# A change to a kernel

A Trainium2 kernel in raw Bass. Each change is traced through the code before it is run; then its result is given, and at the end why.

## The inputs

From the reference program:

~~~python
D_MODEL = 1024
BATCH = 1
SEQ = 512
DEPTH = 2
DEC_BATCH = 1
DEC_SEQ = 64
PAST_LEN = 1024
CHUNK = 64
N_A = DEPTH // 2
N_B = DEPTH - N_A
GROUP = 16
N_GROUPS = D_MODEL // GROUP
P_STATE = 64
HEAD_DIM = 64
V_DIM = 2 * HEAD_DIM
N_HEADS = D_MODEL // V_DIM
D_FF = ((8 * D_MODEL // 3 + 127) // 128) * 128
ROPE_THETA = 10000.0
Q_BLOCK = 128
ALPHA = (2 * DEPTH) ** 0.25
BETA = (8 * DEPTH) ** -0.25
LN_EPS = 1e-5
RMS_EPS = 1e-5
kernel_name = 'yoco_s5_diffattn_streaming_step'
~~~

The reference program's inputs, by name, type and shape:

~~~text
x_prompt: float32 [1, 512, 1024]
x_sample: float32 [1, 64, 1024]
cache_k: float32 [1, 1024, 8, 2, 64]
cache_v: float32 [1, 1024, 8, 128]
state_ssm_re: float32 [1, 1, 64, 64]
state_ssm_im: float32 [1, 1, 64, 64]
ln_g: float32 [2, 3, 1024]
ln_b: float32 [2, 3, 1024]
ffn_w_in: float32 [2, 2, 1024, 5632]
ffn_w_out: float32 [2, 2, 2816, 1024]
ssm_a_re: float32 [1, 64, 64]
ssm_a_im: float32 [1, 64, 64]
ssm_log_dt: float32 [1, 64]
ssm_b_re: float32 [1, 64, 64, 16]
ssm_b_im: float32 [1, 64, 64, 16]
ssm_c_re: float32 [1, 64, 16, 64]
ssm_c_im: float32 [1, 64, 16, 64]
ssm_d: float32 [1, 1024]
ssm_w_glu: float32 [1, 1024, 2048]
attn_w_q: float32 [1, 1024, 1024]
attn_w_kv: float32 [1024, 2048]
attn_lam: float32 [1, 4, 64]
attn_subln_g: float32 [1, 128]
attn_w_o: float32 [1, 1024, 1024]
~~~

## The kernel

This version passes the check below. Parts that the changes do not touch are left out, as marked.

~~~python
import math
from contextlib import ExitStack
import numpy as np
import concourse.bass as bass
from concourse import mybir
F32 = mybir.dt.float32
F32R = mybir.dt.float32r
I32 = mybir.dt.int32
ALU = mybir.AluOpType
ACT = mybir.ActivationFunctionType
AX = mybir.AxisListType
P = 128
D = 1024
DT = D // P
SEQ, DEC, PAST = 512, 64, 1024
T = SEQ + DEC
DEPTH = 2
FF = ((8 * D // 3 + 127) // 128) * 128
FT = FF // P
CHUNK = 64
HD, NH = 64, 8
GROUPS, GC, PS = 64, 16, 64
NPAIR = GROUPS // 2
ALPHA = (2 * DEPTH) ** 0.25
LN_EPS = RMS_EPS = 1e-5
SCALE = HD ** -0.5
TT = [(i * P, min(P, T - i * P)) for i in range(5)]
CS = (slice(0, 2 * P), slice(2 * P, T))
NT = (2 * P, T - 2 * P)
# ... lines 30 to 32 left out
GB = 16
NGRP = (NT[0] // (BLK * GB), NT[1] // (BLK * GB))
NBLK = (NT[0] // BLK, NT[1] // BLK)
# ... lines 36 to 39 left out
FIRST, ROWS = {}, []
# ... lines 41 to 72 left out
X_IN, X_GELU, X_LN1, X_LN2, X_LN3, X_ATT, X_LN4 = (8 * i for i in range(7))
# ... lines 74 to 86 left out
def wait(eng, sem, value):
    if value > 0:
        eng.wait_ge(sem, value)
# ... lines 90 to 99 left out
    for _ in range(steps):
# ... lines 101 to 110 left out
def idle(steps):
    for _ in range(steps):
        yield
# ... lines 114 to 116 left out
def finish(beside):
    if beside is not None:
        for _ in beside:
            pass
def build(nc, x_prompt, x_sample, cache_k, cache_v, state_re, state_im, ln_g, ln_b, w_in, w_out,
# ... lines 122 to 125 left out
    with ctx:
        def sem(name):
            return ctx.enter_context(nc.semaphore(name))
        start = (nc.sbuf_base + 31) // 32 * 32
        room = nc.sbuf_usable_end - start - 64
        ctx.enter_context(nc.sbuf_tensor("slab", [P, room], mybir.dt.uint8))
        class Map:
            def __init__(self, at):
                self.at = at
            def __call__(self, name, shape, dt=F32):
                size = 4 * int(np.prod(shape[1:]))
                t = nc.alloc_sbuf_tensor_at(name, shape, dt, offset=self.at)
                self.at += (size + 31) // 32 * 32
                assert self.at <= start + room, (name, self.at - start, room)
                return t
        keep = Map(start)
        r = keep("r", [P, DT, T])
        x_at = keep.at
        xh = [keep(f"xh{h}", [P, DT, NT[h]], F32R) for h in range(2)]
        xl_at = keep.at
        xl = [keep(f"xl{h}", [P, DT, NT[h]], F32R) for h in range(2)]
        x_end = keep.at
# ... lines 148 to 152 left out
        ident = keep("ident", [P, P])
        vec = keep("vec", [P, P])
        small = keep("small", [P, 16])
# ... lines 156 to 161 left out
        ln_end = keep.at
        sil = keep("sil", [P, NMAX])
        hf = keep("hf", [P, NMAX])
        h_at = keep.at
# ... lines 166 to 197 left out
        xtok += [gm(f"xtok{i}", [P, D]) for i in TILES_OF[1]]
        sm = Map(s5_at)
# ... lines 200 to 207 left out
        sa = [nc.alloc_sbuf_tensor_at(f"sa{h}", [P, 4 * NT[h]], F32,
                                      offset=x_at + 4 * DT * (h * NT[0]) + 16 * NT[h]) for h in range(2)]
        sb2 = [nc.alloc_sbuf_tensor_at(f"sb{h}", [P, 4 * NT[h]], F32,
                                       offset=xl_at + 4 * DT * (h * NT[0]) + 16 * NT[h]) for h in range(2)]
# ... lines 212 to 218 stand in the diff
        vT = vm("vT", [P, NH, T])
        vm = Map(km.at - 4 * NH * T)
        ktok = [vm(f"ktok{s}", [P, D]) for s in range(2)]
# ... lines 222 to 228 stand in the diff
        ov = [cm(f"ov{s}", [DEC, P]) for s in range(2)]
        otok = Map(h_at)("otok", [P, 5, D])
# ... lines 231 to 251 stand in the diff
        ps = ctx.enter_context(nc.psum_tensor("tile_ps", [P, PSS, 512], F32))
        misc = ctx.enter_context(nc.psum_tensor("misc", [P, 4, 512], F32))
        mflat = misc[:].rearrange("p b n -> p (b n)")
        scr_w = nc.dram_tensor("scr_w", [DT, P, 2 * 4 * P], F32).ap()
# ... lines 256 to 264 left out
        xh_ready = [sem(f"xh_ready{h}") for h in range(2)]
        x_ready = [sem(f"x_ready{h}") for h in range(2)]
# ... lines 267 to 295 left out
        def link(eng, ins):
            steps[0] += 1
            ins.then_inc(step_, 1)
            eng.wait_ge(step_, steps[0])
# ... lines 300 to 316 left out
        def sp_plain(sp, key, view, count, after=None):
# ... lines 318 to 326 left out
        def act_hi(act, n):
            if n < N_TILES:
# ... lines 329 to 331 left out
                nc.scalar.copy(wh[n % WS][:, 0:k, :], raw[n % RAWS][:, 0:k, :]).then_inc(w_hi, 1)
        def dve_lo(dve, n):
            if n < N_TILES:
                k = ROWS[n]
                dve.wait_ge(w_hi, n + 1)
                nc.vector.tensor_tensor(wl[n % WS][:, 0:k, :], raw[n % RAWS][:, 0:k, :],
                                        wh[n % WS][:, 0:k, :].bitcast(F32), ALU.subtract).then_inc(w_lo, 1)
# ... lines 339 to 341 left out
        def pe_tile(pe, n, h, hi, lo, ready=None, have=0):
# ... lines 343 to 345 left out
            for kk in range(ROWS[n]):
                if ready is not None:
                    pe.wait_ge(ready, have + kk + 1)
                xa, xb = hi[:, kk, 0:NT[h]], lo[:, kk, 0:NT[h]]
                nc.tensor.matmul(o, wh[w][:, kk, :], xa, start=kk == 0, stop=False)
                nc.tensor.matmul(o, wh[w][:, kk, :], xb, start=False, stop=False)
                mm = nc.tensor.matmul(o, wl[w][:, kk, :], xa, start=False, stop=kk == ROWS[n] - 1)
            mm.then_inc(tile_done, 1)
        def bank(n, h):
            return ps[:, n % PSS, 0:NT[h]]
        def pe_plain(pe, key, h, count, have, beside=None):
            for i in range(count):
                pe_tile(pe, FIRST[key] + i, h, xh[h], xl[h], None if i else x_ready[h], have)
                step(beside)
        def pe_in(pe, f, h, p, beside=None):
# ... lines 361 to 363 left out
        def pe_out(pe, f, h, p, beside=None):
# ... lines 365 to 367 left out
        def act_in(act, f, h, p, beside=None):
            N = NT[h]
            for i in range(PARTS[p]):
# ... lines 371 to 378 left out
                nc.scalar.copy(hh[:, i, 0:N], hf[:, 0:N]).then_inc(hh_ready, 1)
                step(beside)
        def act_out(act, f, h, p, beside=None):
            act_prepare(act, ("out", f, h, p), DT, beside)
        def act_prepare(act, key, count, beside):
            for i in range(count):
                act_hi(act, FIRST[key] + i + WS)
                step(beside)
        def dve_in(dve, f, h, p, beside=None):
# ... lines 388 to 399 left out
        def dve_out(dve, f, h, p, beside=None):
            dve_add(dve, ("out", f, h, p), h, 1.0 if p else ALPHA, beside)
        def dve_add(dve, key, h, alpha, beside=None):
            for d in range(DT):
                n = FIRST[key] + d
                dve.wait_ge(tile_done, n + 1)
                nc.vector.scalar_tensor_tensor(out=r[:, d, CS[h]], in0=r[:, d, CS[h]], scalar=alpha, in1=bank(n, h),
                                               op0=ALU.mult, op1=ALU.add).then_inc(drained[n % PSS], 1)
                dve_lo(dve, n + WS)
                step(beside)
# ... lines 410 to 419 left out
        def pool_in(pool, f, h, p, beside=None):
# ... lines 421 to 429 left out
        def pool_out(pool, f, h, p, beside=None):
# ... lines 431 to 458 left out
            def square(d):
                act.wait_ge(ln_cent, 8 * e + d + 1)
                if d > 2:
                    act.wait_ge(ln_zq, 7 * e + max(1, d - 3))
                nc.scalar.activation(sq[d % 3][:, 0:N], r[:, d, CS[h]], ACT.Square).then_inc(ln_sq, 1)
# ... lines 464 to 716 left out
        def v_cmul(dve, orr, oi, ar, ai, br, bi, t0, t1, by=1):
# ... lines 718 to 968 left out
        INPUTS = 4
# ... lines 970 to 1151 left out
        def pool_s5(pool, h):
            at = 0
            for grp in range(2):
                yield from idle(outputs_at(h, grp) + 11 - at)
                at = outputs_at(h, grp) + 13
# ... lines 1157 to 1163 left out
        def pe_s5(pe, h):
            n = NBLK[h]
            yield from idle(INPUTS)
            for dt in range(DT):
# ... lines 1168 to 1177 left out
                for ri in range(2):
                    for q in range(4):
                        mm = nc.tensor.matmul(misc[:, 2 * s + ri, q * n:(q + 1) * n], wt2[s][:, ri, q, :],
# ... lines 1181 to 1183 left out
            at = INPUTS + 2 * DT
            for grp in range(2):
                yield from idle(outputs_at(h, grp) - at)
                at = outputs_at(h, grp) + 4
# ... lines 1188 to 1192 left out
                for d in range(4):
                    pe.wait_ge(s_bl[d], 32 * (2 * h + grp + 1))
                    for q in range(4):
# ... lines 1196 to 1198 left out
                        for ri in range(2):
                            mm = nc.tensor.matmul(o.rearrange("p (g i) -> p g i", i=GB), cp2[d][:, ri, q, :],
# ... lines 1201 to 1205 left out
            if h:
# ... lines 1207 to 1209 left out
                for k in range(4):
                    nc.tensor.transpose(misc[0:NPAIR, 0, k * P:(k + 1) * P], hlast[:, k % 2, k // 2, :],
                                        ident[:]).then_inc(s_st, 1)
            yield
        def act_glu(act, h, beside=None):
            for d in range(DT):
# ... lines 1216 to 1218 left out
                nc.scalar.activation(sil[:, 0:NT[h]], bank(n, h), ACT.Sigmoid).then_inc(drained[n % PSS], 1)
# ... lines 1220 to 1223 left out
        def dve_glu(dve, h, beside=None):
# ... lines 1225 to 1241 left out
        def pool_glu(pool, h, beside=None):
# ... lines 1243 to 1248 left out
        s_rope = sem("heads_rotated")
# ... lines 1250 to 1254 left out
        def act_rope(act, key, h, done, beside=None):
            for j in range(NH):
                n = FIRST[key] + j
                act.wait_ge(tile_done, n + 1)
                wait(act, s_rope, done + j)
                for a, b in ((0, 32), (32, 0), (64, 96), (96, 64)):
                    nc.scalar.copy(sil[a:a + 32, 0:NT[h]], ps[b:b + 32, n % PSS, 0:NT[h]]).then_inc(s_swap, 1)
                act_hi(act, n + WS)
                step(beside)
        def dve_rope(dve, key, h, done, dst, beside=None):
            N = NT[h]
            dve.wait_ge(s_cs, 32)
            for j in range(NH):
# ... lines 1268 to 1271 left out
                nc.vector.tensor_tensor(sil[:, 0:N], sil[:, 0:N], sinT[:, CS[h]], ALU.mult).then_inc(s_rot, 1)
                dve.wait_ge(drained[n % PSS], n // PSS + 1)
                dve.wait_ge(s_rot, done + j + 1)
                nc.vector.tensor_tensor(dst[:, j, CS[h]], hf[:, 0:N], sil[:, 0:N], ALU.add).then_inc(s_rope, 1)
                dve_lo(dve, n + WS)
                dve.wait_ge(s_rope, done + j + 1)
                step(beside)
        def act_v(act, h, beside=None):
            for j in range(NH):
                n = FIRST["kv", h] + NH + j
                act.wait_ge(tile_done, n + 1)
                nc.scalar.copy(vT[:, j, CS[h]], bank(n, h)).then_inc(drained[n % PSS], 1)
                act_hi(act, n + WS)
                step(beside)
        def dve_v(dve, h, beside=None):
# ... lines 1287 to 1289 left out
        def pe_kv_rows(pe):
            for i, (t0, n) in enumerate(TT):
                wait(pe, s_kc, i)
                if i == 0:
                    pe.wait_ge(s_rope, 2 * NH)
                for j in range(NH):
                    mm = nc.tensor.transpose(mflat[0:n, j * P:(j + 1) * P], kT[:, j, t0:t0 + n], ident[:])
                mm.then_inc(s_kvt, 1)
# ... lines 1298 to 1302 left out
                for j in range(NH):
                    mm = nc.tensor.transpose(mflat[0:n, 1024 + j * P:1024 + (j + 1) * P], vT[:, j, t0:t0 + n],
                                             ident[:])
                mm.then_inc(s_kvt, 1)
                yield from idle(3)
        def act_kv_rows(act):
            for i, (t0, n) in enumerate(TT):
# ... lines 1310 to 1312 left out
                nc.scalar.copy(ktok[i % 2][0:n, :], mflat[0:n, 0:1024]).then_inc(s_kc, 1)
# ... lines 1314 to 1322 left out
        def dve_kv_rows(dve):
            nc.vector.memset(vtok[DEC:P, 4, :], 0.0)
            for i, (t0, n) in enumerate(TT):
                yield from idle(2)
                dve.wait_ge(s_kvt, 2 * i + 2)
                nc.vector.tensor_copy(vtok[0:n, i, :], mflat[0:n, 1024:2048]).then_inc(s_vc, 1)
                yield from idle(2)
        ITEMS = 4 * NH
        psb = ps[:].rearrange("p (b m) n -> p b m n", b=2)
        s_qs = sem("queries_staged")
        s_sc = sem("scores")
        s_max = sem("maxima")
        s_exp = sem("exponentials")
# ... lines 1336 to 1338 left out
        s_o = sem("pv_done")
        s_oe = sem("o_copied")
        s_zq = sem("qs_cleared")
        v_mx = sem("v_stats")
        z_qs = sem("sample_queries_staged")
        z_kt = sem("cached_k_transposed")
        z_ktc = sem("cached_k_copied")
        z_sc = sem("sample_scores")
        z_own = sem("sample_own_scores")
# ... lines 1348 to 1357 left out
        z_fin = sem("sample_heads")
        s_sq = sem("squared_outputs")
        s_nq = sem("squared_norms")
        s_ck = [sem(f"cached_k_loaded{s}") for s in range(2)]
# ... lines 1362 to 1379 stand in the diff
            for b in range(2):
# ... lines 1381 to 1386 stand in the diff
                wait(pool, s_sc, it - 1)
# ... lines 1388 to 1409 stand in the diff
            if it == 0:
                pe.wait_ge(s_kc, 5)
                pe.wait_ge(s_vc, 5)
            pe.wait_ge(s_qs, 2 * it + 2)
            if 2 <= it < 4:
                for n in range(FIRST["o", 0] - PSS + 2 * b, FIRST["o", 0] - PSS + 2 * b + 2):
                    pe.wait_ge(drained[n % PSS], n // PSS + 1)
            wait(pe, s_exp, 2 * it - 2)
            kn = (i + 1) * P
            for m in range(2):
                o = bank_pair(it)[:, m]
                nc.tensor.matmul(o[:, 0:kn], qs[b][:, m, :], head(kT, h, slice(0, kn)), start=True, stop=False)
                mm = nc.tensor.matmul(o[:, kn - CHUNK:kn], mask_q, mask_k, start=False, stop=True)
            mm.then_inc(s_sc, 1)
        def pe_attn_start(pe):
            yield from idle(4)
            for it in range(2):
                pe_scores(pe, it)
                yield
        def dve_attn_start(dve):
# ... lines 1430 to 1433 left out
            dve_combine(dve, 0)
# ... lines 1435 to 1440 left out
        def pe_attn(pe):
            def transposes(i, h, b, it):
                pe.wait_ge(s_pr, it + 1)
                wait(pe, s_ptc, it - 1)
                for kt in range(i + 1):
                    mm = nc.tensor.transpose(misc[:, b, kt * P:(kt + 1) * P], ex[b][:, 0, kt * P:(kt + 1) * P],
                                             ident[:])
                mm.then_inc(s_pt, 1)
            def output(i, h, b, it):
                pe.wait_ge(s_ptc, it + 1)
                if it < 2:
                    pe.wait_ge(s_exp, 4)
                wait(pe, s_oe, it - 1)
                for kt in range(i + 1):
# ... lines 1455 to 1473 stand in the diff
                pe.wait_ge(z_ktc, h + 1)
                wait(pe, z_ptc, 2 * (h - 1))
                for c in range(2):
                    mm = nc.tensor.matmul(psb[:, b, c, :], qd[b][:, :], kTc[b][:, c * 512:(c + 1) * 512],
# ... lines 1478 to 1490 stand in the diff
                for kt in range(PAST // P):
                    nc.tensor.transpose(psb[:, b].rearrange("p c n -> p (c n)")[:, kt * P:(kt + 1) * P],
                                        exS[b][:, kt * P:(kt + 1) * P], ident[:])
                nc.tensor.transpose(misc[0:DEC, 2 + b, P:2 * P], exS[b][:, PAST:PAST + DEC], ident[:]).then_inc(z_pt, 1)
                if h + 1 < NH:
                    scores_own(h + 1, 1 - b)
                if h + 2 < NH:
                    cached(h + 2, b)
                pe.wait_ge(z_ptc, 2 * h + 2)
                pe.wait_ge(s_cv[b], 16 * (h // 2 + 1))
                for kt in range(PAST // P):
                    nc.tensor.matmul(misc[:, 2 + b, 2 * P:3 * P], pTS[b][:, kt * P:(kt + 1) * P],
                                     cv[b][:, kt, :], start=kt == 0, stop=False, skip_group_check=True)
                nc.tensor.matmul(misc[:, 2 + b, 2 * P:3 * P], pTS[b][0:DEC, PAST:PAST + P], vhead(4, h, DEC),
# ... lines 1505 to 1525 stand in the diff
            V.tensor_scalar(st[:, 2:4], st[:, 0:2], -SCALE, None, ALU.mult).then_inc(s_max, 1)
# ... lines 1527 to 1533 stand in the diff
            dve.wait_ge(v_rc, 2 * it + 1)
            V.scalar_tensor_tensor(out=st[:, 8:9], in0=st[:, 4:5], scalar=small[:, 1:2], in1=st[:, 7:8],
                                   op0=ALU.mult, op1=ALU.mult).then_inc(v_rc, 1)
# ... lines 1537 to 1553 stand in the diff
                V.reduce_max(st[:, 0:1], psb[:, b].rearrange("p c n -> p (c n)"), axis=AX.X).then_inc(z_big, 1)
            def shift_s(h, b):
                st = stz[:, b]
                dve.wait_ge(z_own, h + 1)
                V.reduce_max(st[:, 1:2], misc[:, 2 + b, 0:DEC], axis=AX.X).then_inc(z_st, 1)
                dve.wait_ge(z_big, h + 1)
                dve.wait_ge(z_st, 2 * h + 1)
                V.tensor_tensor(st[:, 2:3], st[:, 0:1], st[:, 1:2], ALU.max).then_inc(z_st, 1)
                dve.wait_ge(z_st, 2 * h + 2)
                V.tensor_scalar(st[:, 3:4], st[:, 2:3], -SCALE, None, ALU.mult).then_inc(z_max, 1)
            def weights(h, b):
                st = stz[:, b]
                dve.wait_ge(z_exp, 2 * h + 2)
                V.tensor_tensor(st[:, 4:5], st[:, 4:5], st[:, 5:6], ALU.add).then_inc(z_sum, 1)
                dve.wait_ge(z_sum, 2 * h + 1)
                V.reciprocal(st[:, 7:8], st[:, 4:5]).then_inc(z_sum, 1)
                dve.wait_ge(z_sum, 2 * h + 2)
                V.tensor_tensor(st[:, 6:7], st[:, 7:8], small[:, 4:5], ALU.mult).then_inc(z_w, 1)
            def finish(h, b):
                dve.wait_ge(z_ov, h + 1)
# ... lines 1574 to 1621 stand in the diff
            act.wait_ge(s_max, it + 1)
# ... lines 1623 to 1641 stand in the diff
                wait(act, z_pt, h - 1)
                A.activation(exS[b][:, 0:PAST], psb[:, b].rearrange("p c n -> p (c n)"), ACT.Exp, scale=SCALE,
                             bias=st[:, 3:4], accum_out=st[:, 4:5]).then_inc(z_exp, 1)
                A.activation(exS[b][:, PAST:PAST + DEC], misc[:, 2 + b, 0:DEC], ACT.Exp, scale=SCALE,
                             bias=st[:, 3:4], accum_out=st[:, 5:6]).then_inc(z_exp, 1)
            exps_s(0, 0)
            for h in range(NH):
# ... lines 1649 to 1651 left out
                A.copy(pTS[b][:, 0:PAST], psb[:, b].rearrange("p c n -> p (c n)")).then_inc(z_ptc, 1)
                A.copy(pTS[b][0:DEC, PAST:PAST + P], misc[0:DEC, 2 + b, P:2 * P]).then_inc(z_ptc, 1)
                if h + 1 < NH:
                    exps_s(h + 1, 1 - b)
                act.wait_ge(z_o, h + 1)
                act.wait_ge(z_w, h + 1)
# ... lines 1658 to 1686 stand in the diff
                if h < NH:
                    wait(sp, z_kt, h - 1)
                    sp.dma_start(ck[h % 2][:], cache_k[0].rearrange("(a p) h m d -> p a h (m d)", p=P)[:, :, h]
                                 ).then_inc(s_ck[h % 2], 16)
# ... lines 1691 to 1699 left out
        def y_psum(i):
            n = TT[i][1]
            pair = {2: ps[0:n, 0:2], 3: ps[0:n, 2:4]}.get(i, misc[0:n, 2:4])
            return pair.rearrange("p c n -> p (c n)")
        def pe_y_rows(pe, i, d):
            t0, n = TT[i]
            return nc.tensor.transpose(y_psum(i)[:, d * P:(d + 1) * P], r[:, d, t0:t0 + n], ident[:])
        def pe_y_a(pe):
            for i in TILES_OF[0]:
                wait(pe, s_yca, i)
                for d in range(DT):
                    pe.wait_ge(ln_out, 8 * 10 + d + 1)
                    mm = pe_y_rows(pe, i, d)
                mm.then_inc(s_yt, 1)
                yield from idle(4)
        def act_y_a(act):
            for i in TILES_OF[0]:
                yield
                act.wait_ge(s_yt, i + 1)
                nc.scalar.copy(ytok[i][:, :], y_psum(i)).then_inc(s_yca, 1)
                yield
                act.wait_ge(s_yca, i + 1)
                act.dma_start(y_prompt[0, TT[i][0]:TT[i][0] + P], ytok[i][:, :]).then_inc(s_yo, 16)
                yield from idle(2)
        def pe_y_b(pe):
# ... lines 1725 to 1727 left out
            for d in range(DT):
                pe.wait_ge(ln_out, 8 * 11 + d + 1)
                for i in TILES_OF[1]:
                    mm = pe_y_rows(pe, i, d)
                    if d == DT - 1:
                        mm.then_inc(s_yt, 1)
        def act_y_b(act):
            for k, i in enumerate((2, 4)):
                act.wait_ge(s_yt, i + 1)
                n = TT[i][1]
                nc.scalar.copy(ytok[i][0:n, :], y_psum(i)).then_inc(s_yca, 1)
# ... lines 1739 to 1744 left out
        def sp_y_b(sp):
            sp.wait_ge(s_ycd, 1)
            sp.dma_start(y_prompt[0, TT[3][0]:TT[3][0] + P], ytok[3][:, :]).then_inc(s_yo, 16)
# ... lines 1748 to 1750 left out
        def _(sp):
# ... lines 1752 to 1778 left out
        def _(act):
# ... lines 1780 to 1823 left out
            beside = act_ln(act, 3, 1, X_LN3)
            act_rope(act, ("q", 0), 0, 2 * NH, beside)
            finish(beside)
            beside = act_attn_start(act)
# ... lines 1828 to 1834 stand in the diff
            beside = act_ln(act, 4, 1, X_LN4)
            ffn(3, 0, beside)
            finish(beside)
            beside = chained(act_ln(act, 5, 0), act_y_a(act))
# ... lines 1839 to 1843 left out
        def _(dve):
# ... lines 1845 to 1872 left out
            dve_rope(dve, ("kv", 0), 0, 0, kT, beside)
            dve_v(dve, 0, beside)
            finish(beside)
            dve_rope(dve, ("kv", 1), 1, NH, kT)
# ... lines 1877 to 1885 left out
            beside = dve_ln(dve, 3, 1)
            dve_rope(dve, ("q", 0), 0, 2 * NH, qT, beside)
            finish(beside)
            beside = dve_attn_start(dve)
# ... lines 1890 to 1896 stand in the diff
            beside = dve_ln(dve, 4, 1)
            ffn(3, 0, beside)
            finish(beside)
            beside = dve_ln(dve, 5, 0)
# ... lines 1901 to 1905 left out
        def _(pool):
# ... lines 1907 to 1936 left out
            finish(pool_ln(pool, 2, 1, X_LN2))
            ffn(2, 0)
            beside = pool_ln(pool, 3, 0, X_LN3)
            ffn(2, 1, beside)
# ... lines 1941 to 1947 stand in the diff
            finish(beside)
            beside = pool_ln(pool, 4, 1, X_LN4)
            ffn(3, 0, beside)
# ... lines 1951 to 1956 left out
        def _(pe):
# ... lines 1958 to 1975 left out
            pe_plain(pe, ("glu", 1), 1, 2 * DT, X_GELU)
# ... lines 1977 to 1983 left out
            pe_plain(pe, ("kv", 0), 0, 2 * NH, X_LN2, beside)
            finish(beside)
            pe_plain(pe, ("kv", 1), 1, 2 * NH, X_LN2)
# ... lines 1987 to 1993 left out
            pe_plain(pe, ("q", 0), 0, NH, X_LN3, beside)
            finish(beside)
            beside = pe_attn_start(pe)
# ... lines 1997 to 2003 stand in the diff
            beside = pe_ln(pe, 4, 1)
            ffn(3, 0, beside)
            finish(beside)
# ... lines 2007 to 2011 left out
def rope_tables():
    half = HD // 2
    inv = (10000.0 ** (-np.arange(half) / half)).astype(np.float32)
    pos = np.concatenate([np.arange(SEQ), PAST + np.arange(DEC)]).astype(np.float32)
# ... lines 2016 to 2022 left out
_OUTS = [(1, SEQ, D), (1, DEC, D), (1, 1, GROUPS, PS), (1, 1, GROUPS, PS), (1, SEQ, NH, 2, HD),
         (1, SEQ, NH, 2 * HD), (1, 1, GROUPS, PS), (1, 1, GROUPS, PS), (1, DEC, NH, 2, HD),
         (1, DEC, NH, 2 * HD)]
def kernel(**inputs):
# ... lines 2027 to 2033 left out
    for name in _INS + list(consts):
        a = _np.ascontiguousarray(inputs[name] if name in inputs else consts[name])
        arrays[f"in_{name}_dram"] = a
        args.append(nc.dram_tensor(f"in_{name}_dram", a.shape, _mybir.dt.from_np(a.dtype), kind="ExternalInput").ap())
    for i, shape in enumerate(_OUTS):
        args.append(nc.dram_tensor(f"out_{i}_dram", shape, F32, kind="ExternalOutput").ap())
# ... lines 2040 to 2042 left out
~~~

## The check

Each version is built for the chip and then run in the instruction-level simulator with its race detector on. The run must end, and the outputs must be finite and agree with the reference within bounds. A version can fail by a data race, a semaphore race, a deadlock, NaN or inf, wrong values, a read of memory that it has not written, or a refusal by the build. The simulator fills memory that was never written with NaN and refuses most reads of bytes that still belong to an earlier tile.

## Change 1, to the kernel above

~~~diff
--- before.py
+++ after.py
@@ -212,7 +212,9 @@
         km = Map(free_at)
         cosT = km("cosT", [P, T])
         sinT = km("sinT", [P, T])
+        kt_at = km.at
         kT = km("kT", [P, NH, T])
+        vt_at = km.at
         vtok = km("vtok", [P, 5, D])
         qT = km("qT", [P, NH, T])
         vm = Map(km.at)
@@ -222,7 +224,8 @@
         cm = Map(km.at)
         ck = [cm(f"ck{s}", [P, PAST // P, P]) for s in range(2)]
         cv = [cm(f"cv{s}", [P, PAST // P, P]) for s in range(2)]
-        sts = cm("sts", [P, 2, 16])
+        sts = cm("sts", [P, 4, 12])
+        qd = [cm(f"qd{s}", [P, P]) for s in range(2)]
         ssq = cm("ssq", [P, 5 * NH])
         nrm = cm("nrm", [P, 2, 5 * NH])
         stz = cm("stz", [P, 2, 8])
@@ -231,21 +234,19 @@
         xa = Map(x_at)
         ex = [xa(f"ex{s}", [P, 2, SEQ]) for s in range(2)]
         xa = Map(xl_at)
-        qd = [xa(f"qd{s}", [P, P]) for s in range(2)]
-        pts_at = xa.at
         pT = [xa(f"pT{s}", [P, SEQ]) for s in range(2)]
         qs = [xa(f"qs{s}", [P, 2, P]) for s in range(2)]
-        assert xa.at <= xl_at + 4 * DT * NT[0]
-        exS, kTc = [], []
-        for s in range(2):
-            xb = Map((x_at, xl_at)[s] + 4 * DT * NT[0])
-            exS.append(xb(f"exS{s}", [P, PAST + DEC]))
-            kTc.append(xb(f"kTc{s}", [P, PAST]))
-            assert xb.at <= (xl_at, x_end)[s]
-        pTS = [Map((x_at, pts_at)[s])(f"pTS{s}", [P, (PAST // P + 1) * P]) for s in range(2)]
+        xa = Map(kt_at)
+        exS = [xa(f"exS{s}", [P, PAST + DEC]) for s in range(2)]
+        kTc = [xa(f"kTc{s}", [P, PAST]) for s in range(2)]
+        assert xa.at <= vt_at
+        xa = Map(vt_at)
+        pTS = [xa(f"pTS{s}", [P, (PAST // P + 1) * P]) for s in range(2)]
+        assert xa.at <= vt_at + 4 * 4 * D
+        kTs = Map(ln_end)("kTs", [P, NH, DEC])
+        assert ln_end + 4 * NH * DEC <= h_at
         otx = Map(ln_at)
-        obuf = [otx(f"obuf{s}", [P, T]) for s in range(2)]
-        sqb = otx("sqb", [P, D])
+        sqb = [otx(f"sqb{s}", [P, D]) for s in range(2)]
         assert otx.at <= ln_end
         ym = Map(free_at)
         ytok = [ym(f"ytok{i}", [P, D]) for i in range(5)]
@@ -1362,18 +1363,32 @@
         s_cv = [sem(f"cached_v_loaded{s}") for s in range(2)]
         s_on = sem("heads_normalised")
         s_ns = sem("norm_roots")
-        s_ox = sem("o_scaled")
+        s_nr = sem("norm_scales")
         s_ot = sem("o_transposed")
+        s_oh = sem("second_half_of_o_high")
+        s_ol = sem("second_half_of_o_low")
+        s_kts = sem("sample_keys_copied")
+        v_rc = sem("v_reciprocals")
         ITEM = [(i, h) for pair in ((3, 0), (2, 1)) for h in range(NH) for i in pair]
+        SQUARED = (3, 0, 1, 2)
         def item(it):
             i, h = ITEM[it]
             return i, h, it % 2, it
+        OUT_AT = (3, 4, 5, 6)
+        def cached_bank(h):
+            return psb[:, h].rearrange("p c n -> p (c n)") if h < 2 else mflat[:, 0:PAST]
         def bank_pair(it):
             return misc[:, 2 * it:2 * it + 2] if it < 2 else psb[:, it % 2]
         def head(t, h, cols):
             return t[:, h, cols]
         def vhead(i, h, rows_=P):
             return vtok[0:rows_, i, h * P:(h + 1) * P]
+        s_pn = sem("heads_normalised_by_pool")
+        def normalise(eng, i):
+            n = TT[i][1]
+            o3 = otok[0:n, i].rearrange("p (h e) -> p h e", h=NH)
+            eng.tensor_tensor(o3, o3, nrm[0:n, 1, i * NH:(i + 1) * NH].unsqueeze(2).broadcast_to([n, NH, P]),
+                              ALU.mult).then_inc(s_pn if i < 2 else s_on, 1)
         def pool_attn(pool):
             G = nc.gpsimd
             pool.wait_ge(tile_done, FIRST["q", 1])
@@ -1381,6 +1396,19 @@
                 G.memset(qs[b][:].rearrange("p a b -> p (a b)"), 0.0).then_inc(s_zq, 1)
                 G.memset(qd[b][:, :], 0.0).then_inc(s_zq, 1)
             pool.wait_ge(s_zq, 4)
+            def square(n, evicted):
+                pool.wait_ge(s_oe, evicted)
+                wait(pool, s_nq, n - 1)
+                o = otok[:, SQUARED[n], :]
+                G.tensor_tensor(sqb[n % 2][:, :], o, o, ALU.mult).then_inc(s_sq, 1)
+                pool.wait_ge(s_sq, n + 1)
+            def stage(h):
+                b = h % 2
+                wait(pool, z_own, h - 1)
+                for m in range(2):
+                    G.tensor_copy(qd[b][64 * m:64 * m + 64, 64 * m:64 * m + 64],
+                                  qT[64 * m:64 * m + 64, h, SEQ:T]).then_inc(z_qs, 1)
+                pool.wait_ge(z_qs, 2 * h + 2)
             for it in range(ITEMS):
                 i, h, b, _ = item(it)
                 pool.wait_ge(s_rope, (3 if i >= 2 else 2) * NH + h + 1)
@@ -1388,22 +1416,19 @@
                 for m in range(2):
                     G.tensor_copy(qs[b][64 * m:64 * m + 64, m, :],
                                   head(qT, h, slice(i * P, i * P + P))[64 * m:64 * m + 64]).then_inc(s_qs, 1)
+                if it in (22, 26):
+                    pool.wait_ge(s_qs, 2 * it + 2)
+                    square((it - 22) // 4, ITEMS // 2)
             pool.wait_ge(s_rope, 4 * NH)
-            def square(i, n):
-                if i == 0:
-                    pool.wait_ge(s_oe, ITEMS)
-                wait(pool, s_nq, i)
-                G.tensor_tensor(sqb[0:n, :], otok[0:n, i, :], otok[0:n, i, :], ALU.mult).then_inc(s_sq, 1)
             for h in range(NH):
-                b = h % 2
-                wait(pool, z_own, h - 1)
-                for m in range(2):
-                    G.tensor_copy(qd[b][64 * m:64 * m + 64, 64 * m:64 * m + 64],
-                                  qT[64 * m:64 * m + 64, h, SEQ:T]).then_inc(z_qs, 1)
-                if 2 <= h < 6:
-                    pool.wait_ge(z_qs, 2 * h + 2)
-                    square(h - 2, P)
-                    pool.wait_ge(s_sq, h - 1)
+                stage(h)
+                if 1 <= h < 3:
+                    square(h + 1, ITEMS)
+                if h == 4:
+                    pool.wait_ge(s_nr, 1)
+                    for i in range(2):
+                        normalise(G, i)
+                    pool.wait_ge(s_pn, 2)
         def pe_scores(pe, it):
             i, h, b, _ = item(it)
             mask_q, mask_k = maskrow[0:1, 0:P], maskrow[0:1, P:P + CHUNK]
@@ -1455,19 +1480,16 @@
                     mm = nc.tensor.matmul(misc[:, 2 + b, 0:P], pT[b][:, kt * P:(kt + 1) * P], vhead(kt, h),
                                           start=kt == 0, stop=kt == i)
                 mm.then_inc(s_o, 1)
-            for it in range(ITEMS):
-                transposes(*item(it))
-                if it + 2 < ITEMS:
-                    pe_scores(pe, it + 2)
-                output(*item(it))
             def cached(h, b):
                 pe.wait_ge(s_ck[b], 16 * (h // 2 + 1))
-                if h == 0:
+                if h < 2:
+                    pe.wait_ge(s_exp, 2 * ITEMS - 2 + 2 * h)
+                if h == 2:
                     pe.wait_ge(s_ptc, ITEMS)
-                    pe.wait_ge(s_oe, ITEMS)
-                wait(pe, z_ktc, h)
+                wait(pe, z_ktc, h if h >= 2 else 0)
+                wait(pe, s_ol, 2 * (h - 5))
                 for kt in range(PAST // P):
-                    mm = nc.tensor.transpose(mflat[:, kt * P:(kt + 1) * P], ck[b][:, kt, :], ident[:])
+                    mm = nc.tensor.transpose(cached_bank(h)[:, kt * P:(kt + 1) * P], ck[b][:, kt, :], ident[:])
                 mm.then_inc(z_kt, 1)
             def scores_s(h, b):
                 pe.wait_ge(z_qs, 2 * h + 2)
@@ -1478,13 +1500,30 @@
                                           start=True, stop=True)
                 mm.then_inc(z_sc, 1)
             def scores_own(h, b):
+                if h == 0:
+                    pe.wait_ge(s_kts, 1)
+                if h < 2:
+                    pe.wait_ge(s_oe, ITEMS - 1 + h)
                 wait(pe, z_fin, h - 1)
-                nc.tensor.matmul(misc[:, 2 + b, 0:DEC], qd[b][:, :], kT[:, h, SEQ:T], start=True, stop=True,
+                nc.tensor.matmul(misc[:, 2 + b, 0:DEC], qd[b][:, :], kTs[:, h, :], start=True, stop=True,
                                  skip_group_check=True).then_inc(z_own, 1)
-            for h in range(2):
-                cached(h, h)
-                scores_s(h, h)
+            pe_scores(pe, 2)
+            transposes(*item(0))
+            transposes(*item(1))
+            output(*item(0))
+            pe_scores(pe, 3)
+            pe_scores(pe, 4)
+            for it in range(2, ITEMS):
+                transposes(*item(it))
+                output(*item(it - 1))
+                if it + 3 < ITEMS:
+                    pe_scores(pe, it + 3)
+                elif it + 3 < ITEMS + 2:
+                    cached(it + 3 - ITEMS, it + 3 - ITEMS)
+            scores_s(0, 0)
+            output(*item(ITEMS - 1))
             scores_own(0, 0)
+            scores_s(1, 1)
             for h in range(NH):
                 b = h % 2
                 pe.wait_ge(z_exp, 2 * h + 2)
@@ -1505,21 +1544,20 @@
                                  start=False, stop=True, skip_group_check=True).then_inc(z_o, 1)
                 if h + 2 < NH:
                     scores_s(h + 2, b)
-            for h in range(NH):
-                if h == 0:
-                    pe.wait_ge(s_on, 4)
-                if h >= 2:
-                    pe.wait_ge(s_ox, h - 1)
-                for i, (t0, n) in enumerate(TT):
-                    if h == 0 and i == 4:
-                        pe.wait_ge(s_on, 5)
-                    mm = nc.tensor.transpose(mflat[:, (h % 2) * 1024 + t0:(h % 2) * 1024 + t0 + n],
-                                             otok[0:n, i, h * P:(h + 1) * P], ident[0:n, 0:n])
-                mm.then_inc(s_ot, 1)
+                if h in OUT_AT:
+                    pair = OUT_AT.index(h)
+                    pe.wait_ge(s_on, 2)
+                    pe.wait_ge(s_pn, 2)
+                    wait(pe, s_ol, 2 * pair)
+                    for q in range(2):
+                        for i in range(4):
+                            mm = nc.tensor.transpose(misc[:, q, i * P:(i + 1) * P],
+                                                     otok[:, i, (2 * pair + q) * P:(2 * pair + q + 1) * P], ident[:])
+                    mm.then_inc(s_ot, 1)
         def dve_maxima(dve, it):
             V = nc.vector
             i, _, b, _ = item(it)
-            st = sts[:, b]
+            st = sts[:, it % 4]
             dve.wait_ge(s_sc, it + 1)
             V.reduce_max(st[:, 0:2], bank_pair(it)[:, :, 0:(i + 1) * P], axis=AX.X).then_inc(v_mx, 1)
             dve.wait_ge(v_mx, it + 1)
@@ -1527,7 +1565,7 @@
         def dve_combine(dve, it):
             V = nc.vector
             i, _, b, _ = item(it)
-            st = sts[:, b]
+            st = sts[:, it % 4]
             kn = (i + 1) * P
             dve.wait_ge(s_exp, 2 * it + 2)
             V.reciprocal(st[:, 6:8], st[:, 4:6]).then_inc(v_rc, 1)
@@ -1537,17 +1575,19 @@
             dve.wait_ge(v_rc, 2 * it + 2)
             V.scalar_tensor_tensor(out=ex[b][:, 0, 0:kn], in0=ex[b][:, 1, 0:kn], scalar=st[:, 8:9],
                                    in1=ex[b][:, 0, 0:kn], op0=ALU.mult, op1=ALU.add).then_inc(s_pr, 1)
+        def dve_squares(dve, n):
+            dve.wait_ge(s_sq, n + 1)
+            i = SQUARED[n]
+            nc.vector.reduce_sum(ssq[:, i * NH:(i + 1) * NH], sqb[n % 2][:, :].rearrange("p (h e) -> p h e", h=NH),
+                                 axis=AX.X).then_inc(s_nq, 1)
         def dve_attn(dve):
             V = nc.vector
-            for it in range(ITEMS):
-                if it + 1 < ITEMS:
-                    dve_combine(dve, it + 1)
-                if it + 2 < ITEMS:
-                    dve_maxima(dve, it + 2)
             def keys(h, b):
                 dve.wait_ge(z_kt, h + 1)
                 wait(dve, z_sc, h - 1)
-                V.tensor_copy(kTc[b][:, :], mflat[:, 0:PAST]).then_inc(z_ktc, 1)
+                if h == 0:
+                    dve.wait_ge(s_kts, 1)
+                V.tensor_copy(kTc[b][:, :], cached_bank(h)).then_inc(z_ktc, 1)
             def maxima_s(h, b):
                 st = stz[:, b]
                 dve.wait_ge(z_sc, h + 1)
@@ -1574,48 +1614,84 @@
                 V.scalar_tensor_tensor(out=otok[0:DEC, 4, h * P:(h + 1) * P], in0=misc[0:DEC, 2 + b, 2 * P:3 * P],
                                        scalar=stz[0:DEC, b, 6:7], in1=ov[b][:, :],
                                        op0=ALU.mult, op1=ALU.add).then_inc(z_fin, 1)
-            def squares(i, n):
-                if i < 4:
-                    dve.wait_ge(s_sq, i + 1)
+            def low(head_):
+                for k in range(2):
+                    if k == 0:
+                        dve.wait_ge(xh_ready[0], X_ATT + head_ + 1)
+                    else:
+                        dve.wait_ge(s_oh, head_ + 1)
+                    V.scalar_tensor_tensor(out=xl[k][:, head_, 0:2 * P], in0=misc[:, head_ % 2, 2 * P * k:2 * P * (k + 1)],
+                                           scalar=small[:, 3:4], in1=xh[k][:, head_, 0:2 * P].bitcast(F32), op0=ALU.mult,
+                                           op1=ALU.subtract).then_inc(s_ol if k else x_ready[0], 1)
+            for it in range(ITEMS):
+                if it + 1 < ITEMS:
+                    dve_combine(dve, it + 1)
+                if it + 2 < ITEMS:
+                    dve_maxima(dve, it + 2)
                 else:
-                    dve.wait_ge(z_fin, NH)
-                    link(dve, V.tensor_tensor(sqb[0:n, :], otok[0:n, i, :], otok[0:n, i, :], ALU.mult))
-                V.reduce_sum(ssq[0:n, i * NH:(i + 1) * NH], sqb[0:n, :].rearrange("p (h e) -> p h e", h=NH),
-                             axis=AX.X).then_inc(s_nq, 1)
-            def normalise(i):
-                n = TT[i][1]
-                o3 = otok[0:n, i].rearrange("p (h e) -> p h e", h=NH)
-                V.tensor_tensor(o3, o3, nrm[0:n, 1, i * NH:(i + 1) * NH].unsqueeze(2).broadcast_to([n, NH, P]),
-                                ALU.mult).then_inc(s_on, 1)
-            for h in range(2):
-                keys(h, h)
-                maxima_s(h, h)
+                    keys(it + 2 - ITEMS, it + 2 - ITEMS)
+                if it in (23, 27):
+                    dve_squares(dve, (it - 23) // 4)
+            maxima_s(0, 0)
             shift_s(0, 0)
+            maxima_s(1, 1)
             for h in range(NH):
                 b = h % 2
                 if h + 1 < NH:
                     shift_s(h + 1, 1 - b)
                 weights(h, b)
-                if h == NH - 1:
-                    normalise(3)
                 if h + 2 < NH:
                     keys(h + 2, b)
                 finish(h, b)
                 if h + 2 < NH:
                     maxima_s(h + 2, b)
-                if 1 <= h < 5:
-                    squares(h - 1, P)
-                if h == NH - 2:
+                if h < 2:
+                    dve_squares(dve, 2 + h)
+                if h == 2:
                     dve.wait_ge(s_ns, 1)
-                    link(dve, V.reciprocal(nrm[:, 1, 0:32], nrm[:, 0, 0:32]))
-                    normalise(0)
-                    normalise(1)
-                    normalise(2)
-            squares(4, DEC)
+                    V.reciprocal(nrm[:, 1, 0:32], nrm[:, 0, 0:32]).then_inc(s_nr, 1)
+                    dve.wait_ge(s_nr, 1)
+                    normalise(V, 2)
+                    normalise(V, 3)
+                if h in OUT_AT:
+                    for q in range(2):
+                        low(2 * OUT_AT.index(h) + q)
+        def dve_attn_end(dve):
+            V = nc.vector
+            dve.wait_ge(z_fin, NH)
+            link(dve, V.tensor_tensor(sqb[0][0:DEC, :], otok[0:DEC, 4, :], otok[0:DEC, 4, :], ALU.mult))
+            yield
+            V.reduce_sum(ssq[0:DEC, 4 * NH:5 * NH], sqb[0][0:DEC, :].rearrange("p (h e) -> p h e", h=NH),
+                         axis=AX.X).then_inc(s_nq, 1)
+            yield from idle(2)
             dve.wait_ge(s_ns, 2)
             link(dve, V.reciprocal(nrm[0:DEC, 1, 32:40], nrm[0:DEC, 0, 32:40]))
-            normalise(4)
-        v_rc = sem("v_reciprocals")
+            normalise(V, 4)
+            yield from idle(3)
+            dve.wait_ge(xh_ready[1], X_ATT + 8)
+            V.scalar_tensor_tensor(out=xl[1][:, :, 2 * P:NT[1]], in0=misc[:, 0, :].rearrange("p (h n) -> p h n", h=NH),
+                                   scalar=small[:, 3:4], in1=xh[1][:, :, 2 * P:NT[1]].bitcast(F32), op0=ALU.mult,
+                                   op1=ALU.subtract).then_inc(x_ready[1], 8)
+            yield
+        def act_attn_end(act):
+            yield from idle(2)
+            act.wait_ge(s_nq, 5)
+            nc.scalar.activation(nrm[0:DEC, 0, 32:40], ssq[0:DEC, 32:40], ACT.Sqrt, scale=1.0 / P,
+                                 bias=small[0:DEC, 0:1]).then_inc(s_ns, 1)
+            yield from idle(4)
+            act.wait_ge(s_ot, len(OUT_AT) + 1)
+            nc.scalar.activation(xh[1][:, :, 2 * P:NT[1]], misc[:, 0, :].rearrange("p (h n) -> p h n", h=NH), ACT.Copy,
+                                 scale=small[:, 3:4]).then_inc(xh_ready[1], 8)
+            yield
+        def pe_attn_end(pe):
+            yield from idle(5)
+            pe.wait_ge(s_on, 3)
+            pe.wait_ge(s_ol, NH)
+            for h in range(NH):
+                mm = nc.tensor.transpose(misc[:, 0, h * DEC:(h + 1) * DEC], otok[0:DEC, 4, h * P:(h + 1) * P],
+                                         ident[0:DEC, 0:DEC])
+            mm.then_inc(s_ot, 1)
+            yield
         def act_exps(act, it):
             i, _, b, _ = item(it)
             kn = (i + 1) * P
@@ -1623,19 +1699,27 @@
             wait(act, s_pt, it - 1)
             for m in range(2):
                 nc.scalar.activation(ex[b][:, m, 0:kn], bank_pair(it)[:, m, 0:kn], ACT.Exp, scale=SCALE,
-                                     bias=sts[:, b, 2 + m:3 + m], accum_out=sts[:, b, 4 + m:5 + m]).then_inc(s_exp, 1)
+                                     bias=sts[:, it % 4, 2 + m:3 + m], accum_out=sts[:, it % 4, 4 + m:5 + m]).then_inc(s_exp, 1)
         def act_attn(act):
             A = nc.scalar
+            def evict(it):
+                i, h, b, _ = item(it)
+                act.wait_ge(s_o, it + 1)
+                A.activation(otok[:, i, h * P:(h + 1) * P], misc[:, 2 + b, 0:P], ACT.Copy,
+                             scale=sts[:, it % 4, 6:7]).then_inc(s_oe, 1)
             for it in range(ITEMS):
                 i, h, b, _ = item(it)
                 act.wait_ge(s_pt, it + 1)
                 wait(act, s_o, it - 1)
                 A.copy(pT[b][:, 0:(i + 1) * P], misc[:, b, 0:(i + 1) * P]).then_inc(s_ptc, 1)
-                act.wait_ge(s_o, it + 1)
-                A.activation(otok[:, i, h * P:(h + 1) * P], misc[:, 2 + b, 0:P], ACT.Copy,
-                             scale=sts[:, b, 6:7]).then_inc(s_oe, 1)
+                if it:
+                    evict(it - 1)
                 if it + 2 < ITEMS:
                     act_exps(act, it + 2)
+                if it == 8:
+                    act.wait_ge(s_rope, 4 * NH)
+                    A.copy(kTs[:, :, :], kT[:, :, SEQ:T]).then_inc(s_kts, 1)
+            evict(ITEMS - 1)
             def exps_s(h, b):
                 st = stz[:, b]
                 act.wait_ge(z_max, h + 1)
@@ -1658,29 +1742,17 @@
                 wait(act, z_fin, h - 1)
                 A.activation(ov[b][:, :], misc[DEC:P, 2 + b, 2 * P:3 * P], ACT.Copy,
                              scale=stz[DEC:P, b, 6:7]).then_inc(z_ov, 1)
-                if h == NH - 2:
+                if h == 2:
                     act.wait_ge(s_nq, 4)
                     A.activation(nrm[:, 0, 0:32], ssq[:, 0:32], ACT.Sqrt, scale=1.0 / P,
                                  bias=small[:, 0:1]).then_inc(s_ns, 1)
-            act.wait_ge(s_nq, 5)
-            A.activation(nrm[0:DEC, 0, 32:40], ssq[0:DEC, 32:40], ACT.Sqrt, scale=1.0 / P,
-                         bias=small[0:DEC, 0:1]).then_inc(s_ns, 1)
-            for h in range(NH):
-                buf = obuf[h % 2]
-                act.wait_ge(s_ot, h + 1)
-                if h >= 2:
-                    act.wait_ge(x_ready[1], X_ATT + h - 1)
-                A.activation(buf[:, :], mflat[:, (h % 2) * 1024:(h % 2) * 1024 + T], ACT.Copy,
-                             scale=small[:, 3:4]).then_inc(s_ox, 1)
-                act.wait_ge(s_ox, h + 1)
-                for k in range(2):
-                    A.copy(xh[k][:, h, :], buf[:, CS[k]]).then_inc(xh_ready[k], 1)
-        def pool_attn_out(pool):
-            for h in range(NH):
-                for k in range(2):
-                    pool.wait_ge(xh_ready[k], X_ATT + h + 1)
-                    nc.gpsimd.tensor_tensor(xl[k][:, h, :], obuf[h % 2][:, CS[k]], xh[k][:, h, :].bitcast(F32),
-                                            ALU.subtract).then_inc(x_ready[k], 1)
+                if h in OUT_AT:
+                    pair = OUT_AT.index(h)
+                    act.wait_ge(s_ot, pair + 1)
+                    for q in range(2):
+                        for k in range(2):
+                            A.activation(xh[k][:, 2 * pair + q, 0:2 * P], misc[:, q, 2 * P * k:2 * P * (k + 1)], ACT.Copy,
+                                         scale=small[:, 3:4]).then_inc(s_oh if k else xh_ready[0], 1)
         def sp_attn(sp):
             sp.wait_ge(tile_done, FIRST["q", 1])
             for h in range(NH + 1):
@@ -1828,7 +1900,9 @@
             act_rope(act, ("q", 1), 1, 3 * NH, beside)
             finish(beside)
             act_attn(act)
-            act_prepare(act, ("o", 0), DT, None)
+            beside = act_attn_end(act)
+            act_prepare(act, ("o", 0), DT, beside)
+            finish(beside)
             beside = act_ln(act, 4, 0, X_LN4)
             act_prepare(act, ("o", 1), DT, beside)
             finish(beside)
@@ -1890,7 +1964,9 @@
             dve_rope(dve, ("q", 1), 1, 3 * NH, qT, beside)
             finish(beside)
             dve_attn(dve)
-            dve_add(dve, ("o", 0), 0, ALPHA)
+            beside = dve_attn_end(dve)
+            dve_add(dve, ("o", 0), 0, ALPHA, beside)
+            finish(beside)
             beside = dve_ln(dve, 4, 0)
             dve_add(dve, ("o", 1), 1, ALPHA, beside)
             finish(beside)
@@ -1941,7 +2017,6 @@
             finish(beside)
             finish(pool_ln(pool, 3, 1, X_LN3))
             pool_attn(pool)
-            pool_attn_out(pool)
             o_sums(0)
             beside = pool_ln(pool, 4, 0, X_LN4)
             o_sums(1, beside)
@@ -1997,7 +2072,9 @@
             pe_plain(pe, ("q", 1), 1, NH, X_LN3, beside)
             finish(beside)
             pe_attn(pe)
-            pe_plain(pe, ("o", 0), 0, DT, X_ATT)
+            beside = pe_attn_end(pe)
+            pe_plain(pe, ("o", 0), 0, DT, X_ATT, beside)
+            finish(beside)
             beside = pe_ln(pe, 4, 0)
             pe_plain(pe, ("o", 1), 1, DT, X_ATT, beside)
             finish(beside)
~~~

### Trace

1. The diff, in order.
 - Maps: `sts` becomes [P,4,12]. `qd` moves from `xl_at` to the `cm` map. `exS`/`kTc` go over `kT`, `pTS` over `vtok`, `kTs` over `sil`/`hf`. `sqb` is doubled at `ln_at`, and `obuf` goes.
 - Semaphores and helpers: `s_nr`, `s_oh`, `s_ol`, `s_kts`, `s_pn` are new; `cached_bank`, `OUT_AT`, `SQUARED` are added.
 - Pool: squares at items 22 and 26 and at heads 1 and 2; it normalises tiles 0 and 1.
 - PE: scores run three items ahead, outputs one behind; `cached(0)`/`cached(1)` use `psb`; prompt output transposes come at heads 3..6.
 - DVE: `keys(0)`/`keys(1)` enter the item loop; `low` writes `xl`.
 - ACT: `evict` lags one item; it copies `kTs` and writes `xh`.
 - Three `*_attn_end` generators run beside o,0; `pool_attn_out` goes.

2. Do the overlays fit? `kT` has 8·576·4 = 18432 bytes. `exS` takes 2·4352 = 8704 and `kTc` 8192, in all 16896. `pTS` takes 2·4608 = 9216, so `vtok` tiles 0..2 are overlaid and tile 4 at 16384 survives for `vhead(4, h, DEC)`. `kTs` takes 2048 against `sil`+`hf` = 2·320·4 = 2560. `sqb` takes 8192 where 8704 was asserted. The `cm` map grows about 1.1 KiB; its other end is not printed.

3. Is `qd` in `cm` over live data? `vT` starts at the same `km.at` and runs 18432 bytes. `qd` starts at 8192+8192+192 = 16576, so it lies over `vT`. Pool's memset waits `tile_done >= FIRST["q", 1]`. The caller lines around `pe_kv_rows` are left out, but its transposes precede the q tiles if it ran beside earlier work; `cached_k` loads into the same `vT` bytes rely on the same wait. The Trainium skill (TensorE page) says matmuls complete in program order, which carries it.

4. Item pipeline, first trips. `pe_scores(2)` waits `s_exp` 2. `transposes(0)` and `transposes(1)` wait `s_pr` 1 and 2 from `dve_combine(0)` and `(1)`. `output(0)` waits `s_exp` 4 before misc bank 2. `pe_scores(4)` waits `s_exp` 6; ACT trip 0 supplies it after `s_pt` 1 and `s_max` 3. All sources come earlier on their queues.

5. Middle trip, it = 10. PE runs `transposes(10)` (`s_pr` 11, `s_ptc` 9), `output(9)` (`s_ptc` 10, `s_oe` 8), `pe_scores(13)` (`s_exp` 24). ACT trip 9 copies pT, evicts 8, then does exps(11), reaching 24. `evict(8)` needs `s_o` 9, issued in PE trip 9. No cycle.

6. Can `sts` be overwritten before the late evict? Slot 0 of item 8 is reused by item 12. `dve_combine(12)` writes column 6 after `s_exp` 26, which ACT reaches in trip 10; `evict(8)` was in trip 9. ACT is strict FIFO on the skill's PSUM page. Four slots suffice.

7. Last trips. it = 28 issues scores 31. it = 29 issues `cached(0)` into `psb[0]` after `s_exp` 62, so item 30 has left the banks. it = 30 issues `cached(1)` after 64. DVE trip 30 combines 31, then `keys(0)` writes `kTc[0]` over `kT` after `z_kt` 1; `pe_scores(31)` precedes `cached(0)` on PE. The sample columns were copied, as `s_kts` 1 says. `exS` is written by ACT behind `z_max`, later still.

8. Who fills `kTs`? ACT at it = 8 after `s_rope` 32, so `sil` and `hf` are finished with; `scores_own(0)` waits `s_kts`. `pTS` follows `evict(31)`, hence `s_o` 32 and the last prompt read of `vtok`. Is the DMA storing `vtok` tiles 0..2 finished? The stores and their waits stand in lines 1314-1322 and other omitted lines, so this stays unsettled.

9. Squares. Items 0..15 are tiles 3 and 0, so `s_oe` 16 completes both. Pool at it = 22 and 26 gives `s_sq` 1 and 2; DVE trips 23 and 27 take them. `square(2)` waits `s_nq` 1 before reusing `sqb[0]`, `square(3)` waits 2. DVE heads 0 and 1 bring `s_nq` to 4, ACT head 2 gives `s_ns` 1, DVE gives `s_nr` 1. Pool stages head 4 before waiting on it, so `scores_s(4)` is not starved.

10. Misc banks 0 and 1 alternate between cached keys and output transposes. PE head 3 does `scores_s(5)` behind `z_ktc` 6, then pair 0 behind `s_on` 2 and `s_pn` 2. `cached(6)` waits `s_ol` 2, `cached(7)` 4; pairs 1..3 wait 2, 4, 6. `low` increments `s_ol` last for each head, after ACT's reads through `xh_ready[0]` and `s_oh`. These bank accesses are closed.

11. Do `xh`/`xl` rows cover live bytes? `ex` fills `xh[0]`; its last read is `transposes(31)`, before `s_ot` 1. `pT` and `qs` in `xl[0]` end with PE output 31 and scores 31. `exS` and `kTc` are no longer there.

12. Tail. PE finishes o tile 5, then waits `s_on` 3, made by DVE after tile 3; ACT's root came after tile 2 from `s_nq` 5. ACT step 6 takes `s_ot` 5; DVE step 6 takes `xh_ready[1]` 48 and adds 8 to `x_ready[1]`. Half 1 starts behind that, so xh rows by ACT and xl rows by DVE are both covered. Operands are legal: one PSUM input each, F32R outputs.

13. `sqb[0]` is now written and read by DVE while Pool may run `o_sums(0)`. Where Pool's running sum lies inside `ln_at..ln_end` is in omitted lines, so an overlap cannot be asserted.

14. The printed waits close the pipeline, the bank turns and the counts. The riskiest new access is `cached(6)` over pair 0 in misc 0/1, closed by `wait(pe, s_ol, 2 * (h - 5))`. Residual doubt is a race through `vtok` stores or LN scratch, neither shown. The forecast is a pass.

Verdict before the run: it passes the check (chance of passing: 66 in 100).

### Result

The version failed with a data race.

~~~text
PsumBankConflict: PSUM bank conflict (core 0): DVE READ(misc) and the earlier Activation READ(misc) both use PSUM bank 4, partitions 0-31, and nothing orders them: the earlier instruction is Activation instruction #1506 and engine DVE is only synchronized with Activation instructions through #1505.
Prior Instruction I-5057 : ACT Activation out=[dt.float32r@xh1_51_set:[[2560, 128], [1, 256]]] in=[dt.float32@misc_set+256:[[2048, 128], [1, 256]], 0, dt.float32@small_68_set+3:[[16, 128], [1, 1]], 0] func=ActivationFunctionType.Copy  update:S[second_half_of_o_high]++1
Current Instruction I-9743 : DVE TensorScalarPtr wait:S[xh_ready0]>=41 out=[dt.float32r@xl0_52_set:[[2048, 128], [1, 256]]] in=[dt.float32@misc_set:[[2048, 128], [1, 256]], dt.float32@small_68_set+3:[[16, 128], [1, 1]], dt.float32@xh0_50_set:[[2048, 128], [1, 256]]] op0=AluOpType.mult reverse0=False op1=AluOpType.subtract reverse1=False apply_transpose=False is_tensor_scalar_addr=False is_scalar_tensor_tensor=True is_tensor_tensor_scan=False negate_second_output=False  update:S[x_ready0]++1
~~~

## Trying a fix

The message pairs two reads of PSUM bank 4, which is `misc` bank 0 behind the four banks of `ps`. Prior I-5057 is ACT reading columns 256..511 into `xh[1]` and raising `s_oh`. Current I-9743 is DVE reading columns 0..255 into `xl[0]` after `xh_ready0` >= 41, that is `X_ATT + 1`. ACT issues k = 0 and then k = 1 from one bank, and `low` starts its k = 0 read once the first ends. The changed lines split the bank by halves and missed that two engines' reads of one bank and quadrant collide, even at other columns; the Trainium skill (PSUM page) says so. Step 10 called these turns closed. DVE has to wait until ACT's second read of the bank is done. `s_oh` at `head_ + 1` says that for every head and both banks, so one wait inside `low` mends all eight calls.

~~~diff
--- before.py
+++ after.py
@@ -1619,6 +1619,5 @@
                     if k == 0:
                         dve.wait_ge(xh_ready[0], X_ATT + head_ + 1)
-                    else:
-                        dve.wait_ge(s_oh, head_ + 1)
+                    dve.wait_ge(s_oh, head_ + 1)
                     V.scalar_tensor_tensor(out=xl[k][:, head_, 0:2 * P], in0=misc[:, head_ % 2, 2 * P * k:2 * P * (k + 1)],
                                            scalar=small[:, 3:4], in1=xh[k][:, head_, 0:2 * P].bitcast(F32), op0=ALU.mult,
~~~

Both DVE reads of a bank now follow both ACT reads, and the next PE write already waits on `s_ol`. ACT raises `s_oh` without waiting on `low` of that pair, so no cycle arises, and no count or space changes. The remaining risk is a fault this one hid: the tail writes `sqb[0]` while Pool may run `o_sums(0)` in scratch whose lines are left out. The `vtok` stores are a smaller doubt, since `pTS` was likely written before the failing point. A pass is somewhat likelier than not. Chance of passing: 68 in 100.

The patched version failed with a data race.

~~~text
RaceCondition: Single-core race (core 0)
WRITE(zc_70) without proper synchronization with prior op READ(sqb0_172) which is DVE instruction #1928, but this WRITE is only synchronized with DVE instructions through #1926.
Prior Instruction I-9856 : DVE TensorReduce out=[dt.float32@ssq_153_set+32:[[40, 64], [1, 8]]] in=[dt.float32@sqb0_172_set:[[1024, 64], [128, 8], [1, 128]]] op=AluOpType.add axis=AxisListType.X  update:S[squared_norms]++1
Current Instruction I-11919 :  PL TensorTensor wait:S[ln_sum_over_partitions]>=8 out=[dt.float32@zc_70_set:[[320, 128], [1, 256]]] in=[dt.float32@r_49_set:[[4608, 128], [1, 256]], dt.float32@r_49_set+576:[[4608, 128], [1, 256]]] op=AluOpType.add  update:S[ln_sums]++1
~~~

### A second try, on top of the first

The first fault is gone and a second one that it hid now shows. Prior I-9856 is the DVE `reduce_sum` of `dve_attn_end` over `sqb[0]`, raising `s_nq`, DVE #1928. Current I-11919 is Pool adding two `r` tiles into `zc`, ordered behind DVE only through #1926. Its addresses overlap those of `sqb[0]` at `ln_at`; it is likely the first sum of `o_sums(0)`, in left-out lines. The change moved this square into a generator beside `dve_add` and dropped `pool_attn_out`, whose waits had held Pool back. The tail needs scratch outside the LN area. `kTc[0]` is [P, 1024] floats, the same shape; DVE writes it, and its last reader, `scores_s(6)`, precedes `z_fin` 8. A Pool wait could serve too, but it sits beside left-out lines. Both `sqb[0]` accesses of the tail move; Pool's attention squares are closed by `s_nr` 1.

~~~diff
--- before.py
+++ after.py
@@ -1659,7 +1659,7 @@
             V = nc.vector
             dve.wait_ge(z_fin, NH)
-            link(dve, V.tensor_tensor(sqb[0][0:DEC, :], otok[0:DEC, 4, :], otok[0:DEC, 4, :], ALU.mult))
-            yield
-            V.reduce_sum(ssq[0:DEC, 4 * NH:5 * NH], sqb[0][0:DEC, :].rearrange("p (h e) -> p h e", h=NH),
+            link(dve, V.tensor_tensor(kTc[0][0:DEC, :], otok[0:DEC, 4, :], otok[0:DEC, 4, :], ALU.mult))
+            yield
+            V.reduce_sum(ssq[0:DEC, 4 * NH:5 * NH], kTc[0][0:DEC, :].rearrange("p (h e) -> p h e", h=NH),
                          axis=AX.X).then_inc(s_nq, 1)
             yield from idle(2)
~~~

The tail no longer touches the LN scratch, so Pool's sums may start as early as they do. `kTc[0]` is dead by then: DVE has waited for every `z_sc` and for `z_fin` 8. No wait, count or space total changes. The next printed user of those bytes is `ytok`, which comes after later LN work. What remains is a third fault further on, in LN 4 or the o tail, whose lines are largely left out. A pass is likelier than not. Chance of passing: 77 in 100.

The patched version passed the check.

The two runs bear out both causes, and the patched version, not run on a chip, cures both. It gives up only the overlap of DVE's first read of a bank with ACT's second, which was itself the fault. On the k=1 trip the same wait repeats and adds nothing. That Pool's write belongs to `o_sums(0)` stays a guess at left-out lines. That no left-out line still needs the bytes of `kTc[0]` rests on the run that passed, not on the printed code. The last run tested both patches together.

## Why change 1 failed

Before the change ACT alone read the output transposes out of PSUM, and Pool formed `xl` from the SBUF copy in `obuf`.

The second fault has a plainer rule: scratch that another engine reuses must be out of use before that engine writes it, and a wait has to say so. The waits of Pool that are printed after its attention squares concern `z_own`, `z_qs`, `s_nr` and `s_pn`; none covers the sample rows' square in `dve_attn_end`. Before the change Pool waited in `pool_attn_out` for `xh_ready`, which followed the normalising of tile 4 and so the last read of `sqb`.

A chip can be harmed by the first fault too: the skill's figures for PSUM, measured on trn2, have ScalarE-read with VectorE-read in one bank and quadrant raising `PSUM_COLLISION` when the streams overlap, with colliding readers mostly getting wrong data. This kernel was not run on a chip.

The trace in hindsight. Step 10 failed: "`low` increments `s_ol` last for each head, after ACT's reads through `xh_ready[0]` and `s_oh`. These bank accesses are closed." The first sentence holds for the turn back to PE, but the second does not follow: `low` takes the two waits on separate trips, `if k == 0` and `else`. The step checked when the bank is handed back to PE, and never checked ACT against DVE inside the turn. Writing out head 0 in order would have shown it. Step 12 counted PSUM inputs per instruction, which tests operand legality and leaves overlap between engines open.

Step 13 raised the right question about `sqb[0]` and stopped at "an overlap cannot be asserted". The second run answered it: the overlap is real. The printed lines already showed half of the answer, since the diff removes `pool_attn_out` and puts no wait on the sample square in its place.

Step 14 repeated the false claim of step 10 with "The printed waits close the pipeline, the bank turns and the counts". It did name LN scratch as a remaining doubt, which is where the second fault lay, yet the forecast remained a pass.

To carry over. When a change makes two of TensorE, ScalarE and VectorE access one PSUM bank in the same 32-partition quadrant, reads included, list every access each makes there and require every pair across the two engines to be ordered, one way or the other. Disjoint columns do not separate them; different banks or quadrants do. When a change removes an engine's waits, ask which shared scratch they protected.
